# A change to a kernel

A Trainium2 kernel in Tile. Each change is traced through the code before it is run; then its result is given, and at the end why.

## The inputs

From the reference program:

~~~python
D_MODEL = 1024
BATCH = 1
SEQ = 1024
DEPTH = 1
CHUNK = 64
D_MIX = D_MODEL
N_GROUPS = 4
GW = D_MIX // N_GROUPS
HEAD_DIM = 64
N_HEADS_GROUP = GW // HEAD_DIM
ATTN_LEFT_CHUNKS = 8
N_BAND = ATTN_LEFT_CHUNKS + 1
REL_CLIP = 256
ATTN_SCALE = HEAD_DIM ** -0.5
NEG_INF = -1e30
RWKV_W_RANK = 32
RWKV_A_RANK = 32
RWKV_G_RANK = 64
RWKV_GN_EPS = HEAD_DIM * 1e-5
LRU_CONV = 4
LRU_C = 8.0
LRU_BLOCKS = N_HEADS_GROUP
LRU_BLOCK_DIM = GW // LRU_BLOCKS
ATTN_COLS = 3 * GW
HGRN_COLS = 4 * GW
RWKV_COLS = 3 * GW + RWKV_W_RANK + RWKV_A_RANK + RWKV_G_RANK
LRU_COLS = 2 * GW
D_IN = ATTN_COLS + HGRN_COLS + RWKV_COLS + LRU_COLS
MLP_HIDDEN = 4 * D_MODEL
RMS_EPS = 1e-6
kernel_name = 'hybrid_chunk_causal_block'
~~~

The reference program's inputs, by name, type and shape:

~~~text
x: float32 [1, 1024, 1024]
norm_mix_pre: float32 [1, 1024]
norm_mix_post: float32 [1, 1024]
norm_mlp_pre: float32 [1, 1024]
norm_mlp_post: float32 [1, 1024]
w_in: float32 [1, 1024, 3200]
w_out: float32 [1, 1024, 1024]
attn_rel_bias: float32 [1, 4, 513]
hgrn_lb_logits: float32 [1, 256]
hgrn_norm: float32 [1, 256]
rwkv_mu: float32 [1, 896]
rwkv_w0: float32 [1, 256]
rwkv_w2: float32 [1, 32, 256]
rwkv_a0: float32 [1, 256]
rwkv_a2: float32 [1, 32, 256]
rwkv_g2: float32 [1, 64, 256]
rwkv_k_k: float32 [1, 256]
rwkv_k_a: float32 [1, 256]
rwkv_r_k: float32 [1, 4, 64]
rwkv_ln_w: float32 [1, 256]
rwkv_ln_b: float32 [1, 256]
lru_conv_w: float32 [1, 4, 256]
lru_conv_b: float32 [1, 256]
lru_wa: float32 [1, 4, 64, 64]
lru_ba: float32 [1, 256]
lru_wx: float32 [1, 4, 64, 64]
lru_bx: float32 [1, 256]
lru_lambda: float32 [1, 256]
mlp_w1: float32 [1, 1024, 4096]
mlp_w2: float32 [1, 4096, 1024]
~~~

## The kernel

This version passes the check below. Parts that the changes do not touch are left out, as marked.

~~~python
import math
from contextlib import ExitStack
import concourse.bass as bass
import concourse.tile as tile
from concourse import mybir
from concourse._compat import with_exitstack
F32 = mybir.dt.float32
F32R = mybir.dt.float32r
BF16 = mybir.dt.bfloat16
I32 = mybir.dt.int32
AF = mybir.ActivationFunctionType
ALU = mybir.AluOpType
AX = mybir.AxisListType
MULT, ADD, SUB, MAX, MIN = ALU.mult, ALU.add, ALU.subtract, ALU.max, ALU.min
PSUM = bass.MemoryType.PSUM
DRAM = bass.MemoryType.DRAM
P = 128
D = 1024
SEQ = 1024
TH = 512
NK = 8
NHID = 32
NA, NB, NC, ND = 16, 11, 6, 3
NHI, NLO = 8, 9
PB = {"fm": 2, "pa": 2, "py": 1, "ph": 1}
CH = 64
RMS_EPS = 1e-6
GN_EPS = 64 * 1e-5
GELU_C = math.sqrt(2.0 / math.pi)
DECAY_C = math.exp(-0.5)
PRIO_UP = 200
NFILL = 4
NWR, NHL, NHO, NS1, NHL2, NHL3, NHO2, NR2, NXR, NJ = 4, 6, 2, 6, 12, 2, 6, 8, 4, 2
KORD = ((0, 1, 2, 3, 4, 5, 6, 7), (4, 5, 6, 7, 2, 3, 0, 1))
PO0 = (("fm", "fm", "pa", "pa"), ("fm", "fm", "pa", "pa"))
PO1 = (("fm", "fm", "pa", "pa"), ("py", "fm", "pa", "ph"))
NQ = NHID // 4
NTAIL = 2
ORDER = ("RALH", "RHAL")
PRIO = {"p1": 130, "R1": 200, "Rs00": 535, "Ah30": 730, "Rs11": 30, "Hq0": 400, "Ah11": 400, "At1": 400,
# ... lines 41 to 44 left out
LEVELS = (32, 16, 8, 4, 2, 1)
VEC = {}
# ... lines 47 to 51 left out
NVEC = _n
W_LO, W_K, W_R, W_V = 2560, 2048, 1792, 2304
H_Q, H_F, H_I, H_G = 768, 1024, 1280, 1536
A_Q, A_K, A_V = 0, 256, 512
L_X, L_G = 2688, 2944
def win_groups():
    fm = [W_LO, W_K, W_K + P, W_R, W_R + P, W_V, W_V + P, H_F, H_F + P, H_Q, H_Q + P]
    out = [(c, P) for c in fm]
    out += [(H_I, 256), (H_G, 256)]
    out += [(c, P) for c in (A_K, A_K + P, A_Q, A_Q + P)]
    out += [(A_V, 256)]
    out += [(c, P) for c in (L_X, L_X + P, L_G, L_G + P)]
    return out
@with_exitstack
def body(ctx: ExitStack, tc: tile.TileContext, A: dict, out: bass.AP, dbg=None, stop_after=None):
    nc = tc.nc
    V, S, G, T = nc.vector, nc.scalar, nc.gpsimd, nc.tensor
    const = ctx.enter_context(tc.tile_pool(name="const", bufs=1))
    dram = ctx.enter_context(tc.tile_pool(name="dram", bufs=1, space=DRAM))
    small = ctx.enter_context(tc.tile_pool(name="small", bufs=2))
    uid = [0]
    sec = ExitStack()
    def at(*key):
        sec.close()
        n = PRIO.get("".join(map(str, key)), 0)
        if n:
            sec.enter_context(tc.high_priority(offset=n))
    def nm(base):
        uid[0] += 1
        return f"{base}_{uid[0]}"
    def bank(name, tag="pa"):
        return psp.tile([P, 512], F32, tag=tag, name=nm(name), bufs=PB[tag])
    def bank2(name):
        return psp.tile([P, 2, 512], F32, tag="pb", name=nm(name), bufs=1)
    def load(name, shape, pool=const):
        t = pool.tile(shape, F32, tag=name, name=name)
        nc.sync.dma_start(t[:], A[name])
        return t
    vecs = const.tile([P, NVEC], F32, tag="vecs", name="vecs")
    ident = const.tile([P, P], F32, tag="ident", name="ident")
    ones = const.tile([P, P], F32, tag="ones", name="ones")
    G.memset(ones[:], 1.0)
    bcol = const.tile([P, 4], F32, tag="bcol", name="bcol")
    G.memset(bcol[:, 0:1], RMS_EPS)
    G.memset(bcol[:, 1:2], -math.log(2.0))
    G.memset(bcol[:, 2:3], 4.0 * RMS_EPS)
    G.memset(bcol[:, 3:4], GN_EPS)
    warm = const.tile([P, 1], F32, tag="warm", name="warm")
    S.activation(warm[:], bcol[:, 0:1], AF.Sqrt)
    B_EPS, B_LN, B_4EPS, B_GN = (bcol[:, i:i + 1] for i in range(4))
    def vec(name, i=0):
        c = VEC[name] + i
        return vecs[:, c:c + 1]
    consts = {}
    def load_consts():
        for name, shape in (("cmask", [P, 512]), ("masks", [P, 3 * CH]), ("bones", [P, 2]), ("rkw", [P, 4]),
                            ("lo2", [P, 256]), ("lnw", [P, 256]), ("lnb", [P, 256]), ("hnorm", [P, 256]),
                            ("lgate", [P, 512]), ("lam", [P, 2])):
            consts[name] = load(name, shape, keep)
        lm = ub("lm")[:, 0:6 * CH]
        nc.sync.dma_start(lm, A["lmask"])
        lm8 = keep.tile([P, 6 * CH], mybir.dt.uint8, tag="lm8", name="lm8")
        V.tensor_copy(lm8[:], lm)
        consts["lmask"] = lm8
        om = keep.tile([P, 25], F32, tag="om", name="om")
        V.tensor_scalar(om[:, 0:7], vecs[:, VEC["mu"]:VEC["mu"] + 7], -1.0, 1.0, MULT, ADD)
        V.tensor_scalar(om[:, 9:11], vecs[:, VEC["k_k"]:VEC["k_k"] + 2], -1.0, None, MULT)
        for i, name in ((13, "bx"), (15, "k_k"), (17, "k_a"), (21, "w0"), (23, "a0")):
            V.tensor_scalar(om[:, i:i + 2], vecs[:, VEC[name]:VEC[name] + 2], 0.5, None, MULT)
        V.tensor_scalar(om[:, 19:21], om[:, 17:19], -1.0, 1.0, MULT, ADD)
        consts["om"] = om
    def wraw(src):
        raw = wpool[0].tile([P, 1024], F32, tag="wr", name=nm("wr"), bufs=2)
        nc.sync.dma_start(raw[:], src)
        return raw
    def wload(src, eng=None):
        return wparts(wraw(src), eng)
    def wparts(raw, eng=None):
        wp = wpool[0]
        hi = wp.tile([P, 1024], F32R, tag="wh", name=nm("wh"))
        S.copy(hi[:], raw[:])
        lo = wp.tile([P, 1024], F32R, tag="wl", name=nm("wl"))
        V.tensor_tensor(lo[:], raw[:], hi[:].bitcast(F32), SUB)
        return hi, lo
    def split(eng_lo, hi, lo, src, scale=None):
        S.copy(hi, src)
        eng_lo.tensor_tensor(lo, src, hi.bitcast(F32), SUB)
    part1 = ctx.enter_context(ExitStack())
    wpool = [part1.enter_context(tc.tile_pool(name="wp", bufs=2))]
    psp_ = ctx.enter_context(ExitStack())
    psp = psp_.enter_context(tc.tile_pool(name="psp", bufs=1, space=PSUM))
    hp = part1.enter_context(tc.tile_pool(name="hp", bufs=8))
    ma = part1.enter_context(tc.tile_pool(name="ma", bufs=2))
    right = ctx.enter_context(ExitStack())
    keep = right.enter_context(tc.tile_pool(name="keep", bufs=1, side="right"))
    mx = right.enter_context(tc.tile_pool(name="mx", bufs=2, side="right"))
    def u(name, dt=F32):
        return ma.tile([P, 512], dt, tag="ua", name=nm(name), bufs=NA)
    def u3(name, w, dt=F32):
        return ma.tile([P, 512 // w, w], dt, tag="ua", name=nm(name), bufs=NA)
    def ub(name, dt=F32):
        return mx.tile([P, 512], dt, tag="ub", name=nm(name), bufs=NB)
    def uc(name, dt=F32):
        return mx.tile([P, 512], dt, tag="uc", name=nm(name), bufs=NC)
    def ud(name, dt=F32):
        return mx.tile([P, 512], dt, tag="ud", name=nm(name), bufs=ND)
    def ub3(name, w, dt=F32):
        return mx.tile([P, 512 // w, w], dt, tag="ub", name=nm(name), bufs=NB)
    def w4(name, shape):
        return mx.tile(shape, F32, tag="w4", name=nm(name), bufs=2)
    early = {}
    lastc = keep.tile([P, 7], F32, name="lastc")
    x3c = [keep.tile([P, 3], F32, name=f"x3c{j}") for j in range(2)]
    hlast = [keep.tile([P, 1], F32, name=f"hlast{j}") for j in range(2)]
    kk = [keep.tile([P, SEQ], F32, name=f"kk{j}") for j in range(2)]
    vv = keep.tile([P, NK, 256], F32, name="vv")
    sp8 = keep.tile([P, 4], F32, name="sp8")
    zqs = [keep.tile([P, 4, 2, CH], F32, name=f"zq{i}") for i in range(2)]
    rs_ = [keep.tile([P, 4], F32, name=f"rs{i}") for i in range(2)]
    rb_ = [keep.tile([P, TH], F32, name=f"rb{i}") for i in range(2)]
    Sbds = [keep.tile([P, 2, P], F32, name=f"Sbd{i}") for i in range(2)]
    hS = [keep.tile([P, CH], F32, name=f"hS{j}") for j in range(2)]
# ... lines 174 to 178 left out
    x1d = dram.tile([SEQ, D], F32, name="x1d")
    mixd = [dram.tile([NK, P, TH], F32, name=f"mixd{i}") for i in range(2)]
    def parts_in(hf, k, h):
        hi = hp.tile([P, TH], F32R, tag="hh", name=nm("hh"), bufs=NHI)
        S.mul(hi[:], h[:], vec("g_pre", k))
        lo = hp.tile([P, TH], F32R, tag="hl", name=nm("hl"), bufs=NLO)
        V.scalar_tensor_tensor(lo[:], h[:], vec("g_pre", k), hi[:].bitcast(F32), MULT, SUB)
        return hi, lo
    def xload(hf, k, tile):
        h = tile([P, TH], F32, name=nm("xT"))
        nc.sync.dma_start(h[:], A["xT"][:, k, hf * TH:(hf + 1) * TH])
        return h
    def inv_rms(pss, rs):
        S.activation(rs[:], pss, AF.Sqrt, bias=B_EPS, scale=1.0 / D)
        V.reciprocal(rs[:], rs[:])
    def spread(hf):
        rb = bank("rb")
        for t in range(4):
            dg = small.tile([P, P], F32, tag="pdg", name=nm("pdg"))
            V.tensor_scalar(dg[:], ident[:], rs_[hf][:, t:t + 1], None, MULT)
            T.matmul(rb[:, t * P:(t + 1) * P], ones[:], dg[:], start=True, stop=True)
        S.copy(rb_[hf][:], rb[:])
    def prep0():
        nc.sync.dma_start(vecs[:], A["vecs"])
        cols = W_LO, W_K
        hs, xs, ws = [], [], []
        for k in range(NK):
            xs.append(xload(0, k, lambda s, d, name: hp.tile(s, d, tag="hl", name=name, bufs=NLO)))
            if k < 2:
                ws.append(wraw(wsrc[cols[k]][0]))
        nc.sync.dma_start(ident[:], A["ident"])
        for k, h in enumerate(xs):
            hs.append(parts_in(0, k, h))
            if k < 2:
                early[cols[k]] = wparts(ws[k], (V, G)[k])
        stats(0)
        proj_pair(hs, *cols)
        spread(0)
        return hs
    def stats(hf):
        ss = small.tile([P, 4, 2], F32, tag="prs", name=nm("prs"))
        for t in range(4):
            for n in range(2):
                xt = ub("xsq")
                nc.sync.dma_start(xt[:], A["x"][hf * TH + t * P:hf * TH + (t + 1) * P, n * 512:(n + 1) * 512])
                S.activation(xt[:], xt[:], AF.Square, accum_out=ss[:, t, n:n + 1])
        V.tensor_tensor(rs_[hf][:], ss[:, :, 0], ss[:, :, 1], ADD)
        inv_rms(rs_[hf][:], rs_[hf])
    def prep1():
        hs = []
        for k in range(NK):
            h = xload(1, k, lambda s, d, name: hp.tile(s, d, tag="hl", name=name, bufs=NLO))
            hs.append(parts_in(1, k, h))
        return hs
    done = {}
    def proj_pair(hs, *cols):
        w = [early.pop(c) if c in early else wload(wsrc[c][0]) for c in cols]
        pss = [bank("fm", "fm") for _ in cols]
        for k in range(NK):
            for ps, (wh, wl) in zip(pss, w):
                mm_in(ps, wh, wl, hs, k)
        done.update(zip(cols, pss))
    def mm_in(ps, wh, wl, hs, k):
        hi, lo = hs[k]
        ks = slice(k * P, (k + 1) * P)
        T.matmul(ps[:], wh[:, ks], hi[:], start=(k == 0), stop=False, skip_group_check=True)
        T.matmul(ps[:], wl[:, ks], hi[:], start=False, stop=False, skip_group_check=True)
        T.matmul(ps[:], wh[:, ks], lo[:], start=False, stop=(k == NK - 1), skip_group_check=True)
    def proj_fm(hs, col):
        if col in done:
            return done.pop(col)
        wh, wl = wload(wsrc[col][0])
        ps = bank("fm", "fm")
        for k in range(NK):
            mm_in(ps, wh, wl, hs, k)
        return ps
    def proj_tm(hs, col):
        pss = [bank("tm", "fm") for _ in range(2)]
        for i, src in enumerate(wsrc[col]):
            wh, wl = wload(src)
            for t in range(4):
                tsl = slice(t * P, (t + 1) * P)
                o = pss[t // 2][:, 256 * (t % 2):256 * (t % 2) + 256]
                for kk in range(4):
# ... lines 263 to 265 left out
                    last = k == NK - 1
                    T.matmul(o, hi[:, tsl], wh[:, cs], start=(k == 0 and t % 2 == 0), stop=False, skip_group_check=True)
                    T.matmul(o, lo[:, tsl], wh[:, cs], start=False, stop=False, skip_group_check=True)
                    T.matmul(o, hi[:, tsl], wl[:, cs], start=False, stop=last, skip_group_check=True)
        return [pss[t // 2][:, 256 * (t % 2):256 * (t % 2) + 256] for t in range(4)]
    def c3(ap, t=CH):
        return ap.rearrange("p (c t) -> p c t", t=t)
    rw_state = {}
    def rwkv_shift(hf, ps, j, name):
        om = consts["om"]
        pc = u("pcs")
        V.tensor_tensor(pc[:], ps[:], rb_[hf][:], MULT)
        tmp = u("shtmp")
        S.activation(tmp[:], pc[:], AF.Identity, scale=om[:, j:j + 1])
        xs = u(name)
        V.scalar_tensor_tensor(xs[:, 1:TH], pc[:, 0:TH - 1], vec("mu", j), tmp[:, 1:TH], MULT, ADD)
        if hf == 0:
            V.tensor_copy(xs[:, 0:1], tmp[:, 0:1])
            V.tensor_copy(lastc[:, j:j + 1], pc[:, TH - 1:TH])
        else:
            V.scalar_tensor_tensor(xs[:, 0:1], lastc[:, j:j + 1], vec("mu", j), tmp[:, 0:1], MULT, ADD)
        return xs
    def rwkv(hf, hs):
# ... lines 289 to 297 left out
        al, be, kt, rt, vt = [], [], [], [], []
        pbon = bank("pbon")
        lam = small.tile([P, 2, 8], F32, tag="lam", name=nm("lam"))
        for j in range(2):
            at("Rs", j, hf)
            pw = bank("pw")
            T.matmul(pw[:], lo2[0:32, j * P:(j + 1) * P], lot[0:32, :], start=True, stop=True)
            sg = u("sg")
# ... lines 306 to 313 left out
            E = u("E")
# ... lines 315 to 333 left out
            n2 = small.tile([P, 8], F32, tag="n2", name=nm("n2"))
# ... lines 335 to 337 left out
            nb = u("nb")
            S.copy(nb[:].rearrange("p (n d) -> p n d", d=CH), n2[:].unsqueeze(2).to_broadcast([P, 8, CH]))
            for t in range(4):
                T.transpose(pnb[:, t * P:(t + 1) * P], nb[:, t * P:(t + 1) * P], ident[:])
# ... lines 342 to 356 left out
            v = rwkv_shift(hf, proj_fm(hs, W_V + j * P), 4 + j, "xv")
            pv = bank("pv")
            for t in range(4):
                T.transpose(pv[:, t * P:(t + 1) * P], v[:, t * P:(t + 1) * P], ident[:])
            vj = u3("vt", P)
            S.copy(vj[:], pv[:].rearrange("p (t f) -> p t f", f=P))
            vt.append(vj)
            al.append(al_)
            be.append(be_)
            kt.append(kt_)
            rt.append(rt_)
        bon = small.tile([P, 16], F32, tag="bon", name=nm("bon"))
        S.copy(bon[:], pbon[:, 0:16])
        QUADS = ((0, 0), (1, 1), (0, 1), (1, 0))
        def half(i):
            return slice(64 * i, 64 * i + 64)
        at("Rc", hf)
        Ld, Lo = u3("Ld", 32), u3("Lo", 32)
        plt = bank2("plt")
        for ti in range(4):
            for j in range(2):
                o = half(2 * ti + j)
                for p, cc in QUADS:
                    csl = half(2 * ti + cc)
                    T.matmul(plt[half(cc), p, o], be[j][half(p), csl], al[j][half(p), csl], start=True, stop=True)
        p4 = plt[:].rearrange("q p (n t) -> q p n t", t=CH)
        for b in range(4):
            r = slice(32 * b, 32 * b + 32)
            cc = 32 * (b % 2)
            S.copy(Ld[r].rearrange("q (p n) t -> q p n t", p=2), p4[r, :, :, cc:cc + 32])
        for c in range(2):
            r = slice(64 * c, 64 * c + 32)
            S.copy(Lo[r].rearrange("q (p n) t -> q p n t", p=2), p4[r, :, :, 32:64])
        at("Ri", hf)
        d1 = dram.tile([P, 16, 16], F32, tag="d1", name=nm("d1"), bufs=2)
        d2 = dram.tile([2, P, 16, 16], F32, tag="d2", name=nm("d2"), bufs=2)
# ... lines 393 to 404 left out
        XT = w4("XT", [P, 16, CH])
# ... lines 406 to 471 left out
        st = small.tile([P, 16, 6], F32, tag="st", name=nm("st"), bufs=1)
        mv = small.tile([P, 16, 2], F32, tag="mv", name=nm("mv"), bufs=1)
        for uu in range(2):
            for i in range(2):
# ... lines 476 to 499 left out
                Rs = mx.tile([P, 256], F32, tag="Rs", name=nm("Rs"), bufs=2)
                Us = mx.tile([P, 256], F32, tag="Us", name=nm("Us"), bufs=2)
# ... lines 502 to 509 left out
                for cc in range(2):
# ... lines 511 to 514 left out
                    if Sbd is not None:
# ... lines 516 to 520 left out
                        SL = mx.tile([P, 2, P], F32, tag="SL", name=nm("SL"), bufs=1)
# ... lines 522 to 560 left out
        rstd = small.tile([P, 16], F32, tag="grs", name=nm("grs"), bufs=1)
# ... lines 562 to 587 left out
    def to_mix(y, hf, f0, tile2k, ptag):
        for j in range(2):
            pm = bank("pm", ptag)
            for t in range(4):
                T.transpose(pm[:, t * P:(t + 1) * P], y[t // 2][:, t % 2, j * P:(j + 1) * P], ident[:])
            m = tile2k("mx")
            S.copy(m[:], pm[:])
            nc.sync.dma_start(mixd[hf][f0 + j], m[:])
    def hgrn(hf, hs):
        lmask = consts["lmask"][:]
        at("Hf", hf)
        fq, fs = [], []
        kp = mx.tile([P, 2, 512], F32, tag="kp", name=nm("kp"), bufs=1)
        for j in range(2):
            pf = proj_fm(hs, H_F + j * P)
            f = ub("f")
            V.tensor_tensor(f[:], pf[:], rb_[hf][:], MULT)
            S.activation(kp[:, j, :], f[:], AF.Abs)
            S.activation(kp[:, j, :], kp[:, j, :], AF.Exp, scale=-1.0)
            fs.append(f)
        S.activation(kp[:], kp[:], AF.Ln, bias=1.0)
        for j in range(2):
            f, key = fs[j], kp[:, j, :]
            lf = ub("lf")
            V.scalar_tensor_tensor(lf[:], f[:], 0.0, key, MIN, SUB)
            V.tensor_tensor(key, lf[:], f[:], SUB)
            S.activation(key, key, AF.Exp, bias=B_LN)
            cum = f
            V.tensor_tensor_scan(cum[:], consts["cmask"][:], lf[:], 0.0, MULT, ADD)
            fq.append((key, cum))
        at("Hq", hf)
        for j in range(2):
            pq = proj_fm(hs, H_Q + j * P)
            q = ub("q")
            V.tensor_tensor(q[:], pq[:], rb_[hf][:], MULT)
            q2 = ub("q2")
            S.activation(q2[:], q[:], AF.Tanh, scale=0.5)
            V.scalar_tensor_tensor(q2[:], q2[:], 1.0, q[:], ADD, MULT)
            fq[j] = (*fq[j], q2)
        at("Hv", hf)
        iv = [ub3("iv", P) for _ in range(2)]
        gg = [ub3("gg", P) for _ in range(2)]
        pi = proj_tm(hs, H_I)
        for t in range(4):
            for j in range(2):
                S.mul(iv[j][:, t, :], pi[t][:, j * P:(j + 1) * P], rs_[hf][:, t:t + 1])
        pg = proj_tm(hs, H_G)
        for t in range(4):
            th = ub("th")
            g = th[:, 256:512]
            S.mul(g, pg[t], rs_[hf][:, t:t + 1])
            S.activation(th[:, 0:256], g, AF.Tanh, scale=0.5)
            for j in range(2):
                js = slice(j * P, (j + 1) * P)
                V.scalar_tensor_tensor(gg[j][:, t, :], th[:, js], 1.0, g[:, js], ADD, MULT)
        for j in range(2):
            key, cum, q2 = fq[j]
            at("Hz", j, hf)
            G.tensor_tensor(gg[j][:], gg[j][:],
                            consts["hnorm"][:, j * P:(j + 1) * P].unsqueeze(1).to_broadcast([P, 4, P]), MULT)
            att = [ub3("att", P) for _ in range(2)]
            for p in range(2):
                G.memset(att[p][:], 0.0)
            for li, h in enumerate(LEVELS):
                v4 = lambda t: t.rearrange("p (b two h) -> p b two h", two=2, h=h)
                z = ub("z")
                z4 = v4(z[:])
                if h > 1:
                    c4 = v4(cum[:])
                    ref = c4[:, :, 0, h - 1:h].to_broadcast([P, TH // (2 * h), h])
                    G.tensor_tensor(z4[:, :, 1, :], c4[:, :, 1, :], ref, SUB)
                    G.tensor_tensor(z4[:, :, 0, :], ref, c4[:, :, 0, :], SUB)
                    S.activation(z[:], z[:], AF.Exp)
                    V.tensor_tensor(z4[:, :, 0, :], z4[:, :, 0, :], v4(key)[:, :, 0, :], MULT)
                else:
                    G.tensor_tensor(z4[:, :, 1, :], v4(cum[:])[:, :, 1, :], v4(cum[:])[:, :, 0, :], SUB)
                    S.activation(z4[:, :, 1, :], z4[:, :, 1, :], AF.Exp)
                    G.tensor_copy(z4[:, :, 0, :], v4(key)[:, :, 0, :])
                zq = zqs[li % 2]
                for p in range(2):
                    r = slice(64 * p, 64 * p + 64)
                    up = lambda t: t[r].rearrange("p (t b two h) -> p t b two h", t=4, two=2, h=h)[:, :, :, 1, :]
                    V.tensor_tensor(zq[r, :, p, :].rearrange("p t (b h) -> p t b h", h=h), up(z), up(q2), MULT)
                pz = bank("pz", "ph")
                for t in range(4):
                    T.matmul(pz[:, t * P:(t + 1) * P], z[:, t * P:(t + 1) * P], zq[:, t, :, :].rearrange("p a b -> p (a b)"), start=True, stop=True)
                for p in range(2):
                    V.copy_predicated(att[p][:].rearrange("p t (b two h) -> p t b two h", two=2, h=h)[:, :, :, 1, :],
                                      lmask[:, li * CH:(li + 1) * CH].rearrange("p (b h) -> p b h", h=h).unsqueeze(1)
                                      .to_broadcast([P, 4, CH // h, h]),
                                      pz[:].rearrange("p (t c b h) -> p t c b h", t=4, c=2, h=h)[:, :, p])
            dq = ub("dq")
            G.tensor_tensor(dq[:], q2[:], key, MULT)
            pdt = bank("pdt", "ph")
            for t in range(4):
                T.matmul(pdt[:, 2 * t:2 * t + 2], dq[:, t * P:(t + 1) * P], consts["bones"][:], start=True, stop=True)
            dots = small.tile([P, 4, 2], F32, tag="dots", name=nm("dots"))
            S.copy(dots[:], pdt[:, 0:8].rearrange("p (t h) -> p t h", h=2))
            at("Hs", j, hf)
            qe = ub("qe")
            S.activation(qe[:], cum[:], AF.Exp)
            lamz = small.tile([P, 8], F32, tag="lamz", name=nm("lamz"))
            qe3, c38 = c3(qe[:]), c3(cum[:])
            S.copy(lamz[:], qe3[:, :, CH - 1])
            V.tensor_tensor(qe[:], qe[:], q2[:], MULT)
            ke = ub("ke")
            G.tensor_tensor(c3(ke[:]), c38[:, :, CH - 1:CH].to_broadcast([P, 8, CH]), c38, SUB)
            S.activation(ke[:], ke[:], AF.Exp)
            V.tensor_tensor(ke[:], ke[:], key, MULT)
            pke = bank("pke", "ph")
            for t in range(4):
                T.transpose(pke[:, t * P:(t + 1) * P], ke[:, t * P:(t + 1) * P], ident[:])
            ket = ub3("ket", P)
            S.copy(ket[:], pke[:].rearrange("p (t f) -> p t f", f=P))
            sall = ub3("sall", CH)
            for cc in range(2):
                pin = bank("pin", "ph")
                r = slice(64 * cc, 64 * cc + 64)
                for t in range(4):
                    for p in range(2):
                        ps_ = slice(64 * p, 64 * p + 64)
                        T.matmul(pin[ps_, t * CH:(t + 1) * CH], ket[r, t, ps_], iv[j][r, t, ps_], start=True, stop=True)
                S.copy(sall[:, cc::2, :], pin[:, 0:256].rearrange("p (t v) -> p t v", v=CH))
            for c in range(8):
                if c or hf:
                    prev = hS[j][:] if c == 0 else sall[:, c - 1, :]
                    V.scalar_tensor_tensor(sall[:, c, :], prev, lamz[:, c:c + 1], sall[:, c, :], MULT, ADD)
            o = ub3("o", P)
            for p in range(2):
                po = bank("po", "ph")
                r = slice(64 * p, 64 * p + 64)
                for t in range(4):
                    T.matmul(po[:, t * CH:(t + 1) * CH], att[p][:, t, :], iv[j][:, t, r], start=(t == 0), stop=False,
                             skip_group_check=True)
                for c in range(8):
                    st_ = hS[j][r, :] if c == 0 else sall[r, c - 1, :]
                    if c == 0 and hf == 0:
                        continue
                    t, cc = c // 2, c % 2
                    T.matmul(po[64 * cc:64 * cc + 64, t * CH:(t + 1) * CH], qe[r, c * CH:(c + 1) * CH], st_,
                             start=False, stop=True, skip_group_check=True)
                G.tensor_tensor(o[:, :, r], iv[j][:, :, r], dots[:, :, p:p + 1].to_broadcast([P, 4, CH]), MULT)
                V.tensor_tensor(o[:, :, r], po[:, 0:256].rearrange("p (t v) -> p t v", v=CH), o[:, :, r], ADD)
            G.tensor_copy(hS[j][:], sall[:, 7, :])
            sq = ub("osq")
            S.activation(sq[:].rearrange("p (t f) -> p t f", f=P), o[:], AF.Square)
            ms = small.tile([P, 8], F32, tag="hms", name=nm("hms"))
            V.tensor_reduce(ms[:], sq[:].rearrange("p (n v) -> p n v", v=CH), AX.X, ADD)
            S.activation(ms[:], ms[:], AF.Sqrt, bias=B_4EPS, scale=4.0 / CH)
            V.reciprocal(ms[:], ms[:])
            o3 = o[:].rearrange("p t (h v) -> p (t h) v", v=CH)
            V.tensor_tensor(o3, o3, ms[:].unsqueeze(2).to_broadcast([P, 8, CH]), MULT)
            V.tensor_tensor(o[:], o[:], gg[j][:], MULT)
            if dbg:
                dbg(f"yb{hf}{j}", o)
            pm = bank("pm", "ph")
            for t in range(4):
                T.transpose(pm[:, t * P:(t + 1) * P], o[:, t, :], ident[:])
            m = ub("mx")
            S.copy(m[:], pm[:])
            nc.sync.dma_start(mixd[hf][2 + j], m[:])
    def attention(hf, hs):
# ... lines 750 to 752 left out
        for j in range(2):
# ... lines 754 to 757 left out
            V.scalar_tensor_tensor(q[:], pq[:], 0.125, rb_[hf][:], MULT, MULT)
            qs.append(q)
        pv = proj_tm(hs, A_V)
        for t in range(4):
            S.mul(vv[:, 4 * hf + t, :], pv[t], rs_[hf][:, t:t + 1])
        for j in range(2):
            bias = mx.tile([P, 2, 640], F32, tag="bias", name=nm("bias"), bufs=1)
            for t in range(4):
# ... lines 766 to 774 left out
                scs = [mx.tile([P, 640], F32, tag="sc", name=nm("sc"), bufs=2) for _ in range(2)]
                stat2 = small.tile([P, 2, 4], F32, tag="stat", name=nm("stat"), bufs=2)
# ... lines 777 to 792 left out
                for p in range(2):
# ... lines 794 to 796 left out
                    pt = mx.tile([P, 5, P], F32, tag="pt", name=nm("pt"), bufs=2)
# ... lines 798 to 805 left out
                rn = mx.tile([P, P], F32, tag="rn", name=nm("rn"), bufs=3)
# ... lines 807 to 819 left out
    def lru_setup():
        lam = consts["lam"][:]
        w = [keep.tile([P, 2], F32, name=f"lw{i}") for i in range(4)]
# ... lines 823 to 837 left out
    def lru(hf, hs):
# ... lines 839 to 841 left out
        cvp = mx.tile([P, 2, TH], F32, tag="cvp", name=nm("cvp"), bufs=1)
# ... lines 843 to 900 left out
    def out_load(hf, land=None):
        mhl = {}
        for k in KORD[hf]:
            m = land[k] if land else hp.tile([P, TH], F32, tag="hl", name=nm("mraw"), bufs=NLO)
            nc.sync.dma_start(m[:], mixd[hf][k])
            hi = hp.tile([P, TH], F32R, tag="hh", name=nm("mh"), bufs=NHI)
            lo = hp.tile([P, TH], F32R, tag="hl", name=nm("ml"), bufs=NLO)
            split(V, hi[:], lo[:], m[:])
            mhl[k] = (hi, lo)
        return mhl
    def out_mm(hf, mhl):
# ... lines 912 to 915 left out
        ss = small.tile([P, 4, 2], F32, tag="oss", name=nm("oss"))
# ... lines 917 to 937 left out
    def residual(hf, ys, ss):
        rs = small.tile([P, 4], F32, tag="ors", name=nm("ors"))
        V.tensor_tensor(rs[:], ss[:, :, 0], ss[:, :, 1], ADD)
        inv_rms(rs[:], rs)
        s2 = small.tile([P, 4, 2], F32, tag="oss", name=nm("oss"))
# ... lines 943 to 957 left out
        r2 = small.tile([P, 4], F32, tag="mrs", name=nm("mrs"))
# ... lines 959 to 967 left out
    def part2():
        right.close()
        pw1 = ctx.enter_context(tc.tile_pool(name="pw1", bufs=1, side="right", reuse_waits="tile"))
        ctx2 = ctx.enter_context(ExitStack())
        pb0 = ctx2.enter_context(tc.tile_pool(name="pb0", bufs=1, side="right", reuse_waits="tile"))
        raw0_ = ctx2.enter_context(ExitStack())
        praw0 = raw0_.enter_context(tc.tile_pool(name="praw0", bufs=1, side="right", reuse_waits="tile"))
        raw0 = [praw0.tile([P, TH], F32, name=f"raw0{k}") for k in range(NK)]
        B1 = [(pb0.tile([P, TH], F32R, name=f"b1h{k}"), pb0.tile([P, TH], F32R, name=f"b1l{k}")) for k in range(NK)]
        def raw(name):
            return pw1.tile([P, 1024], F32, tag="wr", name=nm(name), bufs=NWR)
        nhl = [0]
        hl2 = []
        def hl(name):
            nhl[0] += 1
            if hl2 and nhl[0] % (NHL + hl2[-1][1]) >= NHL:
                t = hl2[-1][0].tile([P, 2, 512], F32R, tag="hl2", name=nm(name), bufs=hl2[-1][1])
            else:
                t = pw1.tile([P, 2, 512], F32R, tag="hl", name=nm(name), bufs=NHL)
            return t
        def parts(src, name, eng):
            t = hl(name)
            S.copy(t[:, 0, :], src)
            eng.tensor_tensor(t[:, 1, :], src, t[:, 0, :].bitcast(F32), SUB)
            return t[:, 0, :], t[:, 1, :]
        hx = [[dram.tile([P, 2, 512], F32, name=f"hx{i}_{q}") for q in range(NQ)] for i in range(7)]
        tx = [[dram.tile([P, 2, 512], F32, name=f"tx{i}_{q}") for q in range(NQ)] for i in range(3)]
        def mm1(ps, w, b, start, stop):
            wh, wl = w
            for k in range(4):
                ks = slice(k * P, (k + 1) * P)
                bh, bl = b[k]
                T.matmul(ps[:], wh[:, ks], bh[:], start=(start and k == 0), stop=False, skip_group_check=True)
                T.matmul(ps[:], wh[:, ks], bl[:], start=False, stop=False, skip_group_check=True)
                T.matmul(ps[:], wl[:, ks], bh[:], start=False, stop=(stop and k == 3), skip_group_check=True)
        def relu2(dst, src):
            S.activation(dst, src, AF.Relu)
            S.activation(dst, dst, AF.Square)
        def ho(name):
            return pw1.tile([P, 512], F32, tag="ho", name=nm(name), bufs=NHO)
        def ho2(name):
            return psc.tile([P, 512], F32, tag="ho2", name=nm(name), bufs=NHO2)
        def put(p, i, h):
            nc.sync.dma_start(hx[i][p // 2][:, p % 2, :], h[:])
        def w2_sums(p):
            b = psc.tile([P, 3, 512], F32, tag="w2s", name=nm("w2s"), bufs=1)
            ps_ = slice(512 * (p % 2), 512 * (p % 2) + 512)
            b11, b12, b22 = (b[:, i, :] for i in range(3))
            for i, c in enumerate((0, 1, 3)):
                nc.sync.dma_start(b[:, i, :], A["w2"][c, p // 2][:, ps_])
            V.tensor_tensor(b22, b22, b12, SUB)
            V.tensor_tensor(b12, b12, b11, SUB)
            V.tensor_tensor(b11, b22, b11, ADD)
            for i, t in enumerate((b12, b11, b22)):
                nc.sync.dma_start(tx[i][p // 2][:, p % 2, :], t)
        def w1load(c):
            r = raw("w1")
            nc.sync.dma_start(r[:], A["w1"][c])
            return r
        def up_first(p):
            r0 = w1load(2 * p)
            w = [parts(r0[:, i * 512:(i + 1) * 512], "w11", V) for i in range(2)]
            a = bankm("pa_")
            mm1(a, w[0], B1[0:4], True, True)
            s1 = pw1.tile([P, 512], F32, tag="s1", name=nm("s1"), bufs=NS1)
            S.copy(s1[:], a[:])
            return r0, a, s1, w[1]
        def up_c11(p, a, w):
            mm1(a, w, B1[4:8], False, True)
            h = ho("ho")
            relu2(h[:], a[:])
            put(p, 0, h)
            return h
        def up_rest(p, r0, a, s1, w12):
# ... lines 1042 to 1050 left out
            s5 = psc.tile([P, 512], F32, tag="s5", name=nm("s5"), bufs=2)
# ... lines 1052 to 1056 left out
            s6 = psc.tile([P, 512], F32, tag="s6", name=nm("s6"), bufs=2)
# ... lines 1058 to 1100 left out
        def h2t(ys, k, newbank):
            ps = newbank("h2")
            for t in range(4):
                T.transpose(ps[:, t * P:(t + 1) * P], ys[t, k // 4][:, (k % 4) * P:(k % 4 + 1) * P], ident[:])
            return ps
# ... lines 1106 to 1119 left out
        ps2 = ctx.enter_context(tc.tile_pool(name="ps2", bufs=1, space=PSUM, reuse_waits="tile"))
        def bankm(name):
            return ps2.tile([P, 512], F32, tag="m", name=nm(name), bufs=8)
        fst = []
        def fill(n):
            for p in range(0, n, 2):
                q = range(p, min(p + 2, n))
                for p in q:
                    fst.append(up_first(p))
                for p in q:
                    up_c11(p, fst[p][1], fst[p][3])
# ... lines 1131 to 1134 left out
        pb1 = pb1_.enter_context(tc.tile_pool(name="pb1", bufs=1, reuse_waits="tile"))
        Bt = [[(pb1.tile([P, TH], F32R, name=f"bt{i}h{k}"), pb1.tile([P, TH], F32R, name=f"bt{i}l{k}"))
# ... lines 1137 to 1139 left out
        praw1 = raw1_.enter_context(tc.tile_pool(name="praw1", bufs=1, reuse_waits="tile"))
        raw1 = [praw1.tile([P, TH], F32, name=f"raw1{k}") for k in range(NK)]
        def bsplit(i, k, src, eng):
            split(eng, Bt[i][k][0][:], Bt[i][k][1][:], src)
# ... lines 1144 to 1172 left out
        psc = pb1_.enter_context(tc.tile_pool(name="psc", bufs=1, reuse_waits="tile"))
# ... lines 1174 to 1185 left out
        p2r, p2h, p2a = (ctx.enter_context(tc.tile_pool(name=f"p2{x}", bufs=1, reuse_waits="tile"))
                         for x in "rha")
        hl2.append((p2h, NHL2))
        gml = p2a.tile([P, D], F32, name="gml")
        c11, c12, c21, c22 = ([p2a.tile([P, 512], F32, name=f"c{n}{t}") for t in range(4)] for n in (11, 12, 21, 22))
        nraw = [0]
        def raw2(name):
            nraw[0] += 1
            if nraw[0] % (NWR + NR2) < NWR:
                return raw(name)
            return p2r.tile([P, 1024], F32, tag="wr2", name=nm(name), bufs=NR2)
        def load(src, name):
            r = raw2(name)
            nc.sync.dma_start(r[:], src)
            return r
        def split2(r, name):
            h, l = hl(name), hl(name)
            h_, l_ = (z[:].rearrange("p a b -> p (a b)") for z in (h, l))
            S.copy(h_, r[:])
            V.tensor_tensor(l_, r[:], h_.bitcast(F32), SUB)
            return h, l
        W2 = lambda c: (lambda q: load(A["w2"][c, q], "wb"))
        TX = lambda i: (lambda q: load(tx[i][q][:].rearrange("p a b -> p (a b)"), "wt"))
        def t4(q):
            r, r2 = W2(2)(q), TX(1)(q)
            V.tensor_tensor(r[:], r[:], r2[:], SUB)
            return r
        def mm2(banks, x, y, t, i, start, stop):
            (ah, al), (bh, bl) = x, y
            tsl = slice(t * P, (t + 1) * P)
            o = banks[t][:]
            T.matmul(o, ah[:, i, tsl], bh[:, i, :], start=start, stop=False, skip_group_check=True)
            T.matmul(o, ah[:, i, tsl], bl[:, i, :], start=False, stop=False, skip_group_check=True)
            T.matmul(o, al[:, i, tsl], bh[:, i, :], start=False, stop=stop, skip_group_check=True)
# ... lines 1220 to 1235 left out
        def whole(*a):
            for _ in product(*a):
                pass
        def four():
            return [bankm("q") for _ in range(4)]
        ss = small.tile([P, 8, 4], F32, tag="fss", name="fss", bufs=1)
        def square(src, r, j):
            junk = p2a.tile([P, 512], F32, tag="junk", name=nm("junk"), bufs=NJ)
            S.activation(junk[:], src, AF.Square, accum_out=ss[:, r, j:j + 1])
        def xres(r):
            xt = p2a.tile([P, 1024], F32, tag="xr", name=nm("x1r"), bufs=NXR)
            nc.sync.dma_start(xt[:], x1d[r * P:(r + 1) * P, :])
            return xt
        def finish(r, c, j, rs, xt):
            js = slice(j * 512, (j + 1) * 512)
            V.scalar_tensor_tensor(c[:], c[:], rs, xt[:, js], MULT, ADD)
            nc.sync.dma_start(out[r * P:(r + 1) * P, js], c[:])
# ... lines 1253 to 1300 left out
        for t in product(3, t4, a, True, NTAIL):
# ... lines 1302 to 1304 left out
            V.tensor_tensor(c21[t][:], c21[t][:], g0, MULT)
            S.activation(ss[:, r, 3:4], ss[:, r, 0:1], AF.Sqrt, bias=ss[:, r, 2:3], scale=1.0 / D)
            V.reciprocal(ss[:, r, 3:4], ss[:, r, 3:4])
            finish(r, c21[t], 0, ss[:, r, 3:4], xts[t])
            finish(r, c22[t], 1, ss[:, r, 3:4], xts[t])
        at()
    def early_by(n):
        return tc.high_priority(offset=n) if n else ExitStack()
    for hf in range(2):
        if hf == 0:
            with early_by(PRIO.get("p0", 0)):
                hs = prep0()
            load_consts()
            for z in zqs + Sbds:
                G.memset(z[:], 0.0)
        else:
            with early_by(PRIO.get("p1", 0)):
                hs = prep1()
        for f in ORDER[hf]:
            with early_by(PRIO.get(f + str(hf), 0)):
                {"R": rwkv, "A": attention, "L": lru, "H": hgrn}[f](hf, hs)
                at()
            if f == "R" and hf == 0:
                at("st")
                lru_setup()
# ... lines 1330 to 1335 left out
def pack(inputs):
    import numpy as np
    f = {k: np.asarray(v) for k, v in inputs.items()}
    a = {}
    x = f["x"][0]
    a["x"] = x
    a["xT"] = x.T.reshape(NK, P, SEQ).transpose(1, 0, 2)
    w_in = f["w_in"][0]
    tiles = []
    for c, w in win_groups():
        per = 1024 // w
        blk = w_in[:, c:c + w].reshape(NK // per, per, P, w).transpose(0, 2, 1, 3).reshape(NK // per, P, 1024)
        tiles.append(blk)
    a["win"] = np.concatenate(tiles, 0)
    fm = lambda v: v.reshape(-1, P).T
    mu = f["rwkv_mu"][0]
    cw = f["lru_conv_w"][0]
    cols = [fm(f["norm_mix_pre"][0]), fm(f["norm_mlp_pre"][0]), fm(mu), fm(f["rwkv_w0"][0]), fm(f["rwkv_a0"][0]),
            fm(f["rwkv_k_k"][0]), fm(f["rwkv_k_a"][0]), fm(cw.reshape(-1)), fm(f["lru_conv_b"][0]),
            fm(f["lru_ba"][0]), fm(f["lru_bx"][0])]
    a["vecs"] = np.concatenate(cols, 1)
    assert a["vecs"].shape == (P, NVEC)
    a["lam"] = fm(f["lru_lambda"][0])
    a["ident"] = np.eye(P, dtype=np.float32)
    t = np.arange(TH)
    a["cmask"] = np.broadcast_to((t % CH != 0).astype(np.float32), (P, TH))
    s_, t_ = np.meshgrid(np.arange(P), np.arange(P), indexing="ij")
    t64 = np.arange(CH)[None, :]
    ms = [s_[:, :CH] % CH < t64, s_[:, :CH] % CH <= t64, s_[:, :CH] % CH <= t64]
    a["masks"] = np.concatenate(ms, 1).astype(np.float32)
    lm = []
    for h in LEVELS:
        m = (s_ // (2 * h) == t_ // (2 * h)) & (s_ % (2 * h) < h)
        lm.append(m.reshape(P, P // (2 * h), 2, h)[:, :, 1, :].reshape(P, CH))
    a["lmask"] = np.concatenate(lm, 1).astype(np.float32)
    half = np.zeros((P, 2), np.float32)
    half[:CH, 0] = 1
    half[CH:, 1] = 1
    a["bones"] = half
    rk = f["rwkv_r_k"][0].reshape(2, P)
    rkw = np.zeros((P, 4), np.float32)
    for j in range(2):
        rkw[:CH, 2 * j] = rk[j, :CH]
        rkw[CH:, 2 * j + 1] = rk[j, CH:]
    a["rkw"] = rkw
    a["lo2"] = np.concatenate([f["rwkv_w2"][0], f["rwkv_a2"][0], f["rwkv_g2"][0]], 0)
    bc = lambda v: np.broadcast_to(v, (P, v.shape[-1]))
    a["lnw"], a["lnb"], a["hnorm"] = bc(f["rwkv_ln_w"][0]), bc(f["rwkv_ln_b"][0]), bc(f["hgrn_norm"][0])
    g = np.zeros((P, 4, P), np.float32)
    for i, nme in enumerate(("lru_wa", "lru_wx")):
        w = f[nme][0]
        for j in range(2):
            g[:CH, 2 * i + j, :CH] = w[2 * j]
            g[CH:, 2 * i + j, CH:] = w[2 * j + 1]
    a["lgate"] = g.reshape(P, 512)
    rel = np.clip(np.arange(640)[None, :] - 512 - np.arange(P)[:, None], -256, 256) + 256
    ab = f["attn_rel_bias"][0][:, rel]
    ab[:, :CH, 576:] = -1e30
    ab[:, CH:, :CH] = -1e30
    a["abias"] = ab
    a["wout"] = f["w_out"][0].reshape(4, 2, P, 2, 512).transpose(3, 0, 2, 1, 4).reshape(2, 4, P, 1024)
    a["w1"] = f["mlp_w1"][0].reshape(NK, P, NHID, P).transpose(2, 1, 0, 3).reshape(NHID, P, 1024)
    a["w2"] = f["mlp_w2"][0].reshape(NQ, 2, 2, P, 2, 512).transpose(2, 4, 0, 3, 1, 5).reshape(4, NQ, P, 1024)
    a["gpost"], a["gmlp"] = bc(f["norm_mix_post"][0]), bc(f["norm_mlp_post"][0])
    return {k: np.ascontiguousarray(v) for k, v in a.items()}
def kernel(**inputs):
    import concourse.bacc as bacc
    from concourse.bass_utils import run_bass_kernel_spmd
    a = pack(inputs)
    nc = bacc.Bacc("TRN2", target_bir_lowering=False, num_devices=1)
    aps = {k: nc.dram_tensor(f"in_{k}_dram", v.shape, mybir.dt.from_np(v.dtype), kind="ExternalInput").ap()
           for k, v in a.items()}
    o = nc.dram_tensor("out_0_dram", (SEQ, D), F32, kind="ExternalOutput").ap()
    with tile.TileContext(nc) as tc:
        body(tc, aps, o)
    r = run_bass_kernel_spmd(nc, [{f"in_{k}_dram": v for k, v in a.items()}], core_ids=[0])
    return r.results[0]["out_0_dram"].reshape(1, SEQ, D)
~~~

## The check

Each version is built for the chip and then run in the instruction-level simulator with its race detector on. The run must end, and the outputs must be finite and agree with the reference within bounds. A version can fail by a data race, a semaphore race, a deadlock, NaN or inf, wrong values, a read of memory that it has not written, or a refusal by the build. The simulator fills memory that was never written with NaN and refuses most reads of bytes that still belong to an earlier tile. Tile gives a tile its slot at its first write; tiles of one tag take their slots in the order in which the code first writes them, while other ready work may be reordered; a deadlock over slots is found when the kernel is built. The race detector takes semaphore waits and drains, with what follows from them, as order. Queue order serves between TensorE's matmuls and transposes, except in the row-tile case below; on another engine it does not order a compute instruction's write after an earlier compute instruction's read, whatever the distance. It also counts as data races, when nothing orders them, two engines on one PSUM bank and 32-partition quadrant, reads included; two matmuls from different row tiles of one tiling mode into one bank and quadrant; and two Pool instructions in which different Q7 cores both read or both write the same 16 partitions, the cores being counted from each operand's start partition. A wait on an engine's compute instruction covers its earlier compute instructions. Most reads of SBUF or PSUM bytes last written under another tensor's name are refused, padding included.

## Change 1, to the kernel above

~~~diff
--- before.py
+++ after.py
@@ -108,9 +108,9 @@
                             ("lo2", [P, 256]), ("lnw", [P, 256]), ("lnb", [P, 256]), ("hnorm", [P, 256]),
                             ("lgate", [P, 512]), ("lam", [P, 2])):
             consts[name] = load(name, shape, keep)
-        lm = ub("lm")[:, 0:6 * CH]
+        lm = ub("lm")[:, 0:6 * 32]
         nc.sync.dma_start(lm, A["lmask"])
-        lm8 = keep.tile([P, 6 * CH], mybir.dt.uint8, tag="lm8", name="lm8")
+        lm8 = keep.tile([P, 6 * 32], mybir.dt.uint8, tag="lm8", name="lm8")
         V.tensor_copy(lm8[:], lm)
         consts["lmask"] = lm8
         om = keep.tile([P, 25], F32, tag="om", name="om")
@@ -166,7 +166,7 @@
     kk = [keep.tile([P, SEQ], F32, name=f"kk{j}") for j in range(2)]
     vv = keep.tile([P, NK, 256], F32, name="vv")
     sp8 = keep.tile([P, 4], F32, name="sp8")
-    zqs = [keep.tile([P, 4, 2, CH], F32, name=f"zq{i}") for i in range(2)]
+    zqs = [keep.tile([P, 256], F32, name=f"zq{i}") for i in range(2)]
     rs_ = [keep.tile([P, 4], F32, name=f"rs{i}") for i in range(2)]
     rb_ = [keep.tile([P, TH], F32, name=f"rb{i}") for i in range(2)]
     Sbds = [keep.tile([P, 2, P], F32, name=f"Sbd{i}") for i in range(2)]
@@ -271,6 +271,9 @@
     def c3(ap, t=CH):
         return ap.rearrange("p (c t) -> p c t", t=t)
     rw_state = {}
+    QUADS = ((0, 0), (1, 1), (0, 1), (1, 0))
+    def half(i):
+        return slice(64 * i, 64 * i + 64)
     def rwkv_shift(hf, ps, j, name):
         om = consts["om"]
         pc = u("pcs")
@@ -367,9 +370,6 @@
             rt.append(rt_)
         bon = small.tile([P, 16], F32, tag="bon", name=nm("bon"))
         S.copy(bon[:], pbon[:, 0:16])
-        QUADS = ((0, 0), (1, 1), (0, 1), (1, 0))
-        def half(i):
-            return slice(64 * i, 64 * i + 64)
         at("Rc", hf)
         Ld, Lo = u3("Ld", 32), u3("Lo", 32)
         plt = bank2("plt")
@@ -611,10 +611,12 @@
             lf = ub("lf")
             V.scalar_tensor_tensor(lf[:], f[:], 0.0, key, MIN, SUB)
             V.tensor_tensor(key, lf[:], f[:], SUB)
-            S.activation(key, key, AF.Exp, bias=B_LN)
             cum = f
             V.tensor_tensor_scan(cum[:], consts["cmask"][:], lf[:], 0.0, MULT, ADD)
-            fq.append((key, cum))
+            ck = lf
+            V.scalar_tensor_tensor(ck[:], cum[:], math.log(2.0), key, ADD, SUB)
+            S.activation(key, key, AF.Exp, bias=B_LN)
+            fq.append((key, cum, ck))
         at("Hq", hf)
         for j in range(2):
             pq = proj_fm(hs, H_Q + j * P)
@@ -641,13 +643,12 @@
                 js = slice(j * P, (j + 1) * P)
                 V.scalar_tensor_tensor(gg[j][:, t, :], th[:, js], 1.0, g[:, js], ADD, MULT)
         for j in range(2):
-            key, cum, q2 = fq[j]
+            key, cum, ck, q2 = fq[j]
             at("Hz", j, hf)
             G.tensor_tensor(gg[j][:], gg[j][:],
                             consts["hnorm"][:, j * P:(j + 1) * P].unsqueeze(1).to_broadcast([P, 4, P]), MULT)
-            att = [ub3("att", P) for _ in range(2)]
-            for p in range(2):
-                G.memset(att[p][:], 0.0)
+            att = ub3("att", CH)
+            G.memset(att[:], 0.0)
             for li, h in enumerate(LEVELS):
                 v4 = lambda t: t.rearrange("p (b two h) -> p b two h", two=2, h=h)
                 z = ub("z")
@@ -656,26 +657,25 @@
                     c4 = v4(cum[:])
                     ref = c4[:, :, 0, h - 1:h].to_broadcast([P, TH // (2 * h), h])
                     G.tensor_tensor(z4[:, :, 1, :], c4[:, :, 1, :], ref, SUB)
-                    G.tensor_tensor(z4[:, :, 0, :], ref, c4[:, :, 0, :], SUB)
+                    G.tensor_tensor(z4[:, :, 0, :], ref, v4(ck[:])[:, :, 0, :], SUB)
                     S.activation(z[:], z[:], AF.Exp)
-                    V.tensor_tensor(z4[:, :, 0, :], z4[:, :, 0, :], v4(key)[:, :, 0, :], MULT)
                 else:
                     G.tensor_tensor(z4[:, :, 1, :], v4(cum[:])[:, :, 1, :], v4(cum[:])[:, :, 0, :], SUB)
                     S.activation(z4[:, :, 1, :], z4[:, :, 1, :], AF.Exp)
                     G.tensor_copy(z4[:, :, 0, :], v4(key)[:, :, 0, :])
                 zq = zqs[li % 2]
+                V.tensor_tensor(zq[:].rearrange("p (b h) -> p b h", h=h), z4[:, :, 1, :], v4(q2[:])[:, :, 1, :], MULT)
+                pz = bank2("pz")
+                for t in range(4):
+                    for p, cc in QUADS:
+                        c = 2 * t + cc
+                        T.matmul(pz[half(cc), p, 32 * t:32 * t + 32], z[half(p), half(c)], zq[half(p), 32 * c:32 * c + 32],
+                                 start=True, stop=True)
                 for p in range(2):
-                    r = slice(64 * p, 64 * p + 64)
-                    up = lambda t: t[r].rearrange("p (t b two h) -> p t b two h", t=4, two=2, h=h)[:, :, :, 1, :]
-                    V.tensor_tensor(zq[r, :, p, :].rearrange("p t (b h) -> p t b h", h=h), up(z), up(q2), MULT)
-                pz = bank("pz", "ph")
-                for t in range(4):
-                    T.matmul(pz[:, t * P:(t + 1) * P], z[:, t * P:(t + 1) * P], zq[:, t, :, :].rearrange("p a b -> p (a b)"), start=True, stop=True)
-                for p in range(2):
-                    V.copy_predicated(att[p][:].rearrange("p t (b two h) -> p t b two h", two=2, h=h)[:, :, :, 1, :],
-                                      lmask[:, li * CH:(li + 1) * CH].rearrange("p (b h) -> p b h", h=h).unsqueeze(1)
-                                      .to_broadcast([P, 4, CH // h, h]),
-                                      pz[:].rearrange("p (t c b h) -> p t c b h", t=4, c=2, h=h)[:, :, p])
+                    V.copy_predicated(att[:, 4 * p:4 * p + 4, :].rearrange("p t (b two h) -> p t b two h", two=2, h=h)[:, :, :, 1, :],
+                                      lmask[:, li * 32:(li + 1) * 32].rearrange("p (b h) -> p b h", h=h).unsqueeze(1)
+                                      .to_broadcast([P, 4, 32 // h, h]),
+                                      pz[:, p, 0:128].rearrange("p (t b h) -> p t b h", t=4, h=h))
             dq = ub("dq")
             G.tensor_tensor(dq[:], q2[:], key, MULT)
             pdt = bank("pdt", "ph")
@@ -700,34 +700,34 @@
             ket = ub3("ket", P)
             S.copy(ket[:], pke[:].rearrange("p (t f) -> p t f", f=P))
             sall = ub3("sall", CH)
-            for cc in range(2):
-                pin = bank("pin", "ph")
-                r = slice(64 * cc, 64 * cc + 64)
-                for t in range(4):
-                    for p in range(2):
-                        ps_ = slice(64 * p, 64 * p + 64)
-                        T.matmul(pin[ps_, t * CH:(t + 1) * CH], ket[r, t, ps_], iv[j][r, t, ps_], start=True, stop=True)
-                S.copy(sall[:, cc::2, :], pin[:, 0:256].rearrange("p (t v) -> p t v", v=CH))
+            pin = bank2("pin")
+            for t in range(4):
+                for p, cc in QUADS:
+                    T.matmul(pin[half(p), cc, half(t)], ket[half(cc), t, half(p)], iv[j][half(cc), t, half(p)],
+                             start=True, stop=True)
+            S.copy(sall[:].rearrange("p (t c) v -> p c t v", c=2), pin[:, :, 0:256].rearrange("p c (t v) -> p c t v", v=CH))
             for c in range(8):
                 if c or hf:
                     prev = hS[j][:] if c == 0 else sall[:, c - 1, :]
                     V.scalar_tensor_tensor(sall[:, c, :], prev, lamz[:, c:c + 1], sall[:, c, :], MULT, ADD)
             o = ub3("o", P)
-            for p in range(2):
-                po = bank("po", "ph")
-                r = slice(64 * p, 64 * p + 64)
-                for t in range(4):
-                    T.matmul(po[:, t * CH:(t + 1) * CH], att[p][:, t, :], iv[j][:, t, r], start=(t == 0), stop=False,
-                             skip_group_check=True)
-                for c in range(8):
-                    st_ = hS[j][r, :] if c == 0 else sall[r, c - 1, :]
-                    if c == 0 and hf == 0:
-                        continue
-                    t, cc = c // 2, c % 2
-                    T.matmul(po[64 * cc:64 * cc + 64, t * CH:(t + 1) * CH], qe[r, c * CH:(c + 1) * CH], st_,
-                             start=False, stop=True, skip_group_check=True)
-                G.tensor_tensor(o[:, :, r], iv[j][:, :, r], dots[:, :, p:p + 1].to_broadcast([P, 4, CH]), MULT)
-                V.tensor_tensor(o[:, :, r], po[:, 0:256].rearrange("p (t v) -> p t v", v=CH), o[:, :, r], ADD)
+            G.tensor_tensor(o[:].rearrange("p t (h v) -> p (t h) v", v=CH), iv[j][:].rearrange("p t (h v) -> p (t h) v", v=CH),
+                            dots[:].rearrange("p t h -> p (t h)").unsqueeze(2).to_broadcast([P, 8, CH]), MULT)
+            o4 = o[:].rearrange("p t (h v) -> p h t v", v=CH)
+            po = bank("po", "ph")
+            for t in range(4):
+                for p in range(2):
+                    for cc in range(2):
+                        T.matmul(po[half(cc), half(4 * p + t)], att[half(cc), 4 * p + t, :], iv[j][half(cc), t, half(p)],
+                                 start=True, stop=True)
+            V.tensor_tensor(o4, po[:].rearrange("p (h t v) -> p h t v", h=2, v=CH), o4, ADD)
+            ps_ = bank2("ps")
+            for t in range(4):
+                for p, cc in QUADS:
+                    c = 2 * t + cc
+                    st_ = hS[j][half(p), :] if c == 0 else sall[half(p), c - 1, :]
+                    T.matmul(ps_[half(cc), p, half(t)], qe[half(p), half(c)], st_, start=True, stop=True)
+            V.tensor_tensor(o4, ps_[:, :, 0:256].rearrange("p h (t v) -> p h t v", v=CH), o4, ADD)
             G.tensor_copy(hS[j][:], sall[:, 7, :])
             sq = ub("osq")
             S.activation(sq[:].rearrange("p (t f) -> p t f", f=P), o[:], AF.Square)
@@ -1315,7 +1315,7 @@
             with early_by(PRIO.get("p0", 0)):
                 hs = prep0()
             load_consts()
-            for z in zqs + Sbds:
+            for z in Sbds + hS:
                 G.memset(z[:], 0.0)
         else:
             with early_by(PRIO.get("p1", 0)):
@@ -1359,14 +1359,14 @@
     a["ident"] = np.eye(P, dtype=np.float32)
     t = np.arange(TH)
     a["cmask"] = np.broadcast_to((t % CH != 0).astype(np.float32), (P, TH))
-    s_, t_ = np.meshgrid(np.arange(P), np.arange(P), indexing="ij")
+    s_, t_ = np.meshgrid(np.arange(P), np.arange(CH), indexing="ij")
     t64 = np.arange(CH)[None, :]
     ms = [s_[:, :CH] % CH < t64, s_[:, :CH] % CH <= t64, s_[:, :CH] % CH <= t64]
     a["masks"] = np.concatenate(ms, 1).astype(np.float32)
     lm = []
     for h in LEVELS:
-        m = (s_ // (2 * h) == t_ // (2 * h)) & (s_ % (2 * h) < h)
-        lm.append(m.reshape(P, P // (2 * h), 2, h)[:, :, 1, :].reshape(P, CH))
+        m = (s_ % CH // (2 * h) == t_ // (2 * h)) & (s_ % (2 * h) < h)
+        lm.append(m.reshape(P, CH // (2 * h), 2, h)[:, :, 1, :].reshape(P, 32))
     a["lmask"] = np.concatenate(lm, 1).astype(np.float32)
     half = np.zeros((P, 2), np.float32)
     half[:CH, 0] = 1
~~~

### Trace

1. The hunks, in the diff's order.
- `load_consts`: `lm` and `lm8` shrink from 384 to 192 columns (`ub` tile, DMA, `keep` tile).
- `zqs`: each `[P,4,2,CH]` becomes `[P,256]`, 2048 to 1024 bytes per partition.
- `QUADS` and `half` move from `rwkv` to body level.
- `hgrn` Hf: `ck = lf` is written by a new VectorE op, `key`'s Exp moves after it, and `fq` gains `ck`.
- Hz: two `att` tiles become one `[P,8,64]` tile. The lower half of `z` comes from `ck`, `zq` is filled in one op, and `pz` moves to `bank2` as 64-row matmuls with 32 output columns.
- Hs: `pin` and `ps_` use `bank2`; `po` becomes one bank with `start=True` everywhere; `o` is written first by GpSimd, then gets two adds.
- Setup memsets cover `Sbds + hS` instead of `zqs + Sbds`.
- `pack`: `lmask` becomes `[P, 6*32]`.

2. Mask. Does the host array fit the DMA? `t_` now has 64 columns. For h=32, `m.reshape(P,1,2,32)[:,:,1,:]` gives 32 columns; for h=1, `(P,32,2,1)` also gives 32. Six levels make 192, equal to `6 * 32`. `ms` uses `s_[:, :CH]`, which is unchanged by the narrower grid. With `s_ % CH`, both 64-row halves carry the mask of their own chunk. This closes.

3. Names. `half` in `pack` is a local array there; the body-level function is defined before `rwkv` or `hgrn` is called. Nothing is shadowed in the printed part of `hgrn`.

4. The `ck` arithmetic. `key` at that point holds `lf - f`. The scan reads `lf` and writes `cum`, and only then does `V.scalar_tensor_tensor(ck[:], cum[:], math.log(2.0), key, ADD, SUB)` overwrite `lf` with cum + ln 2 − key. Then `ref - ck` is ref − cum + key − ln 2, and Exp gives exp(ref − cum) times the former exp(key − ln 2). `S.activation(key, ...)` follows the read of `key`, and Tile tracks that write after read. The values agree.

5. `z` and `zq`. For h=32, `z4[:, :, 1, :]` has 8 blocks of 32, so 256 columns; for h=1 there are 256 blocks of 1. Chunk c owns `zq` columns 32c to 32c+31 at every level. All 256 columns are written before the matmuls, so dropping the `zqs` memset leaves no unwritten read.

6. PSUM. Can different row tiles meet in one bank and quadrant? `pz[half(cc), p, ...]` takes rows `half(p)` into bank p, so each bank sees one row tile. `pin[half(p), cc, ...]` takes rows `half(cc)` into bank cc. `ps_` matches `pz`. `po[half(cc), ...]` takes rows `half(cc)`, so each partition half of the bank sees one row tile. The banks total fm 2, pa 2, py 1, ph 1 and pb 2 = 8. The reads cover what is written: `pz` columns 0:128, `pin` and `ps_` 0:256, `po` all 512. Every matmul uses `start=True` and none accumulates on another. The Trainium skill's PSUM page says a `first_mm` clears bits and not data, so finished columns survive. This closes.

7. `hS` at hf=0, c=0: `st_ = hS[j][half(p), :]` is now read without a skip. `for z in Sbds + hS: G.memset(z[:], 0.0)` writes it first, under the same name. `ps_` gets zeros there.

8. Slots of tag `ub`. `ck = lf` extends the life of two tiles. Does `NB` = 11 still suffice? In code order the first writes in `hgrn` are f0, f1, lf0, lf1, q0, q2_0, q1, q2_1, iv0, iv1, gg0, gg1, four `th`, then for j=0 `att`, then `z`. The `key` storage is `kp`, which has its own tag.

9. The count for the earlier code at the first `z` of j=0. `lf`, `q` and `th` have finished. Held are cum0, cum1, q2_0, q2_1, iv0, iv1, gg0 and gg1, which is 8. Two `att` make 10 and `z` makes 11. That fits exactly; each later `z` takes the previous one's slot. At `ke`, q2_0 has finished with `V.tensor_tensor(qe[:], qe[:], q2[:], MULT)`: 7 + att 2 + qe + ke = 11. At `o`, the holders are cum1, q2_1, iv 2, gg 2, att 2, qe, sall and o = 11. The count method agrees with the constant.

10. The count after the change.
- End of Hf: cum0, cum1, ck0, ck1 = 4.
- Hq: q2_0 and q2_1 bring it to 6, with `q` passing through.
- Hv: iv 2 and gg 2 bring it to 10; `th` is the 11th and passes through one at a time.
- Hz, j=0: `G.memset(att[:], 0.0)` takes the 11th slot.
- `z = ub("z")`, first written by `G.tensor_tensor(z4[:, :, 1, :], c4[:, :, 1, :], ref, SUB)` at h=32, needs a 12th.

11. Can any of the eleven be released before that write?
- cum0 is read by this very instruction and later by `ke`.
- ck0 is read by the next op, which writes the other half of `z`.
- q2_0 is read by the `zq` product, after `z`.
- iv0 and gg0 are read in Hs, after the level loop.
- cum1, ck1, q2_1, iv1 and gg1 are read only in the j=1 trip, whose `att` and `z` are first written after those of j=0.
- `att` is written by `copy_predicated` from a `pz` that needs `z`.

Every holder has a reader that comes after `z` or depends on it.

12. Could reordering help? First writes of one tag keep code order, so j=1's `z` cannot overtake. `att`'s memset precedes `z` in that order, so it takes its slot first. `at("Hz", j, hf)` alters priority, not slots. The `ub(...)` and `ub3(...)` helpers pass `bufs=NB`, and the diff leaves `NA, NB, NC, ND = 16, 11, 6, 3` alone. The bytes saved in `zqs` and `lm8` do not add a slot to the tag.

13. Other consumers of `ub` (`lm`, `xsq`, and any in the left-out lines) can only add pressure. Left-out parts of `attention`, `lru` and `rwkv` are not needed, since the twelve tiles all lie in printed lines of `hgrn`.

14. Weighing. Mask, algebra, row tiles, bank total and initial values all close. The slot count does not: merging the `att` pair gives back one slot while keeping both `ck` takes two, so 12 live tiles stand against 11 slots at the first `z`. This holds on every schedule and comes up during the build, before any value is computed. The forecast is a deadlock over `ub` slots found when the kernel is built.

Verdict before the run: it deadlocks (chance of passing: 4 in 100).

### Result

The version deadlocked.

~~~text
DeadlockException: Deadlock detected!
Tile z_401_2748 (needed by I-2749, InstTensorTensor from kernel.py::659) is waiting for a slot of tag 'ub' of pool 'mx' (bufs=11); all of that tag's slots are held by att_400_2746, f_356_2369, f_361_2404, gg_378_2495, gg_379_2496, iv_376_2493, iv_377_2494, lf_362_2409, lf_363_2415, q2_369_2454, q2_375_2490.
Tile mh_900_6478 (needed by I-6480, InstTensorCopy from kernel.py::137) is waiting for a slot of tag 'hh' of pool 'hp' (bufs=8); all of that tag's slots are held by hh_461_3253, hh_464_3259, hh_467_3265, hh_470_3271, hh_473_3277, hh_476_3283, hh_479_3289, hh_482_3295.
Tile bias_823_5952 (needed by I-5953, InstDMACopy from kernel.py::769) is waiting for a slot of tag 'bias' of pool 'mx' (bufs=1); all of that tag's slots are held by bias_778_5745.
Tile fm_659_4675 (needed by I-4676, InstMatmult from kernel.py::244) is waiting for a slot of tag 'fm' of pool 'psp' (bufs=2); all of that tag's slots are held by fm_647_4592, fm_652_4627.
Tile wh_675_4749 (needed by I-4750, InstTensorCopy from kernel.py::132) is waiting for a slot of tag 'wh' of pool 'wp' (bufs=2); all of that tag's slots are held by wh_657_4671, wh_663_4707.
Tile wr_682_4865 (needed by I-4866, InstDMACopy from kernel.py::125) is waiting for a slot of tag 'wr' of pool 'wp' (bufs=2); all of that tag's slots are held by wr_674_4747, wr_677_4801.
If the tiles on a line above must be live at the same time, raise bufs= for their tag or give some of them another tag.
  line 1409, in kernel: with tile.TileContext(nc) as tc:
~~~

## Trying a fix

Steps 10 and 11 found this fault: z_401 is the twelfth live tile of tag ub against bufs=11, whose holders include both ck tiles, lf_362 and lf_363. A repair must supply one slot; raising NB keeps ck and spends the bytes freed by zqs.

~~~diff
--- before.py
+++ after.py
@@ -21,5 +21,5 @@
 NK = 8
 NHID = 32
-NA, NB, NC, ND = 16, 11, 6, 3
+NA, NB, NC, ND = 16, 12, 6, 3
 NHI, NLO = 8, 9
 PB = {"fm": 2, "pa": 2, "py": 1, "ph": 1}
~~~

The first z then fits exactly at 12. After the levels ck0 is gone, so the peak at o is 11. The slot costs 2048 bytes per partition on the right side, where zqs freed 2048 and lm8 another 192, so the space total should hold. The remaining risk is a value or race fault behind the deadlock, but the printed masks, views and row tiles agree. Chance of passing: 88 in 100.

The patched version passed the check.

The run confirms that twelve `ub` slots let the build finish and that the version, not run on a chip, agrees with the reference in the simulator. The patch cures the fault for the check. It keeps every part of the change and gives up the 2048 bytes per partition that the smaller `zqs` freed. A tag of its own for `ck` with two slots would be another place to mend; with `NB` left at 11 it would take 4096 bytes per partition instead of 2048. It was not run.

## Why change 1 failed

The deciding rule comes from the stated check: tiles of one tag share its slots, and each takes its slot at its first write, in code order. The build therefore needs as many slots as tiles that must be live together, whatever the schedule.

Before the change each `lf` ended with the scan in Hf, so the two `lf` tiles held nothing during the level loops. That kept the count within `NB`, with no slot to spare.

On a chip. The build stops while the instructions are being ordered, so no program exists and nothing reaches a chip.

The trace in hindsight. The forecast was right. Steps 10 and 11 decided it. Two details are false, neither changing the count.

Step 8: "gg0, gg1, four `th`". Each trip writes `th` through `S.mul(g, pg[t], ...)` before it writes `gg`, so the first `th` precedes both `gg`.

Step 11: "are read only in the j=1 trip". `cum1` is also read in Hf by the `ck` operation, and `q2_1` by its own in-place product in Hq; their last readers are in the j=1 trip. Step 1 leaves out that at h = 1 the lower half of `z` is still copied from `key`, not made from `ck`.

The pass of the patched version, with `NB` at 12, bears out for the simulator the mask, algebra, row-tile and `hS` checks of steps 2 to 7. The verdict used no left-out line.

To carry over. When a change reuses a short-lived tile for a value read much later, recount the live tiles of its tag at each first write up to that last read, setting each slot freed against each one now held longer, and compare with `bufs`.
